# A change to a kernel

A Trainium2 kernel in Tile. Each change is traced through the code before it is run; then its result is given, and at the end why.

## The inputs

From the reference program:

~~~python
D_MODEL = 1024
BATCH = 1
SEQ = 256
DEPTH = 1
SSM_EXPAND = 2
D_INNER = SSM_EXPAND * D_MODEL
SSM_HEAD_DIM = 64
SSM_HEADS = D_INNER // SSM_HEAD_DIM
SSM_GROUPS = 4
D_STATE = 128
CONV_WIDTH = 4
SSD_CHUNK = 128
CONV_DIM = D_INNER + 2 * SSM_GROUPS * D_STATE
ATTN_HEADS = 16
KV_HEADS = 4
HEAD_DIM = 64
WINDOW = 128
N_EXPERTS = 32
TOP_K = 4
D_FF = D_MODEL
SWIGLU_LIMIT = 7.0
SWIGLU_ALPHA = 1.702
MOE_BLOCK = 256
N_BRANCHES = 2
LN_EPS = 1e-5
RMS_EPS = 1e-5
DEEPNORM_ALPHA = (2 * DEPTH) ** 0.25
DEEPNORM_BETA = (8 * DEPTH) ** -0.25
IN_SPLITS = (D_INNER, CONV_DIM, SSM_HEADS, ATTN_HEADS * HEAD_DIM, KV_HEADS * HEAD_DIM, KV_HEADS * HEAD_DIM, N_BRANCHES * D_MODEL)
IN_DIM = sum(IN_SPLITS)
V_SPLIT_INDEX = 5
kernel_name = 'hybrid_ssd_swa_moe_deepnorm'
~~~

The reference program's inputs, by name, type and shape:

~~~text
x: float32 [1, 256, 1024]
w_in: float32 [1, 1024, 8736]
conv_w: float32 [1, 4, 3072]
conv_b: float32 [1, 3072]
dt_bias: float32 [1, 32]
a_log: float32 [1, 32]
d_skip: float32 [1, 32]
ssm_norm_w: float32 [1, 2048]
w_ssm_out: float32 [1, 2048, 1024]
attn_sinks: float32 [1, 16]
w_attn_out: float32 [1, 1024, 1024]
b_gates: float32 [1, 2048]
w_mix_out: float32 [1, 1024, 1024]
ln1_g: float32 [1, 1024]
ln1_b: float32 [1, 1024]
w_router: float32 [1, 1024, 32]
b_router: float32 [1, 32]
w_gate_up: float32 [1, 32, 1024, 2048]
b_gate_up: float32 [1, 32, 2048]
w_down: float32 [1, 32, 1024, 1024]
b_down: float32 [1, 32, 1024]
ln2_g: float32 [1, 1024]
ln2_b: float32 [1, 1024]
~~~

## The kernel

This version passes the check below.

~~~python
import math
from contextlib import ExitStack
import concourse.bass as bass
import concourse.tile as tile
from concourse import mybir
from concourse._compat import with_exitstack
F = mybir.dt.float32
R = mybir.dt.float32r
I32 = mybir.dt.int32
AF = mybir.ActivationFunctionType
OP = mybir.AluOpType
AX = mybir.AxisListType
P = 128
D = 1024
NT = 256
KD = D // P
DI = 2048
NH = 32
NG = 4
NE = 32
CAP = 64
ALPHA = 2.0 ** 0.25
OFF_Z, OFF_XBC, OFF_DT, OFF_Q, OFF_K, OFF_V, OFF_G = 0, 2048, 5120, 5152, 6176, 6432, 6688
NEG = -1.0e30
NPAIR = 10
AH = 9
EXP_LN = "natural_log_exp_and_others"
EXP_TANH = "exp_and_others"
SILU = "silu_and_others"
OVER, AL = 27, 7
BIAS = 12 * 18 + 4
DT, DD, DE = 2, 4, 2
D3 = 4
L1 = 2
LG, LS = 1, 1
R1, R2 = 2.0, 2.0
SIDE = {"bank": 4, "xe": 1, "w4": 4}
TB = {"w1": 4, "w2": 3, "w4": 4}
@with_exitstack
def hybrid_layer(ctx, tc, x, w_in, conv_w, conv_b, dt_bias, a_log, d_skip, norm_w, w_ssm_out,
                 sinks, w_attn_out, b_gates, w_mix, ln1_g, ln1_b, w_router, b_router,
                 w_gate_up, b_gate_up, w_down, b_down, ln2_g, ln2_b, out, cap=CAP):
    nc = tc.nc
    ctx.enter_context(tc.manual_schedule())
    const = ctx.enter_context(tc.tile_pool(name="const", bufs=1))
    gran = ctx.enter_context(tc.tile_pool(name="gran", bufs=NPAIR))
    dram = ctx.enter_context(tc.tile_pool(name="dram", bufs=1, space=bass.MemoryType.DRAM))
    lone = ctx.enter_context(tc.tile_pool(name="lone", bufs=1))
    psum = ctx.enter_context(tc.tile_pool(name="psum", bufs=8, space=bass.MemoryType.PSUM))
    def ptile(name, dt=F):
        return gran.tile([P, 4096], dt, name=name, tag="g")
    def pair(name, dt=F):
        t = ptile(name, dt)
        return t[:, 0:2048], t[:, 2048:4096]
    def bank(name):
        return psum.tile([P, 512], F, name=name, tag="bank")
    def act(o, i, func=AF.Copy, **kw):
        return nc.scalar.activation(o, i, func, **kw)
    def tt(o, a, b, op):
        return nc.vector.tensor_tensor(o, a, b, op=op)
    def ts(o, a, s1, s2, op0, op1=None):
        if op1 is None:
            return nc.vector.tensor_scalar(o, a, s1, None, op0=op0)
        return nc.vector.tensor_scalar(o, a, s1, s2, op0=op0, op1=op1)
    def stt(o, a, s, b, op0, op1, **kw):
        return nc.vector.scalar_tensor_tensor(o, a, s, b, op0=op0, op1=op1, **kw)
    def mm(o, l, r, start, stop):
        return nc.tensor.matmul(o, l, r, start=start, stop=stop)
    def rows(ap, n, off=0):
        return bass.AP(tensor=ap.tensor, offset=ap.offset + off, ap=[[0, P], [1, n]])
    def sub_lo(lo, src, hi):
        tt(lo, src, hi.bitcast(F), OP.subtract)
    stream = []
    def add(ap, b):
        stream.append((ap, b))
    def w_cols(w, k0, nk, c0, nb):
        return w[0, k0 * P:(k0 + nk) * P, c0:c0 + nb].rearrange("(k p) n -> p k n", p=P)
    st = {"dma": 0, "split": 0, "la": 1}
    raws, splits = {}, {}
    single = lone.tile([P, 2048], F, name="single")
    ring = pair("ring")
    early, used, turn_ = {}, [-1, -1], [0]
    def load_raw(i, t):
        ap, nb = stream[i]
        t3 = t.rearrange("p (k n) -> p k n", n=nb)
        nk = 2048 // nb // len(halves(i))
        for k in range(len(halves(i))):
            nc.sync.dma_start(t3[:, k * nk:k * nk + nk], ap[:, k * nk:k * nk + nk])
        raws[i] = t
    def prefetch_raw():
        while st["dma"] < S_E:
            i = st["dma"]
            if i not in early:
                if used[turn_[0]] >= st["split"]:
                    break
                load_raw(i, ring[turn_[0]])
                used[turn_[0]] = i
                turn_[0] ^= 1
            st["dma"] += 1
    def load_early(*idx):
        for i, t in zip(idx, pair("ring")):
            early[i] = t
            load_raw(i, t)
    moe = [0]
    def prefetch(upto):
        while moe[0] < min(upto, len(stream) - S_E):
            m = moe[0]
            ap, nb = stream[S_E + m]
            t = ptile(f"w{m}").rearrange("p (k n) -> p k n", n=nb)
            last = S_E + m == len(stream) - 1
            for ks in (slice(0, 2), slice(2, 3), slice(3, 4)) if last else (slice(0, 4096 // nb),):
                nc.sync.dma_start(t[:, ks], ap[:, ks])
            raws[S_E + m] = t
            moe[0] += 1
    def halves(i):
        return [slice(0, 1024), slice(1024, 2048)] if i == 0 else [slice(0, 2048)]
    clock, due = [0], {}
    def later(d, fn):
        due.setdefault(clock[0] + d, []).append(fn)
    def run_due():
        for t in sorted(t for t in due if t <= clock[0]):
            for fn in due.pop(t):
                fn()
    def weights(i):
        prefetch_raw()
        split_ahead(i)
        prefetch_raw()
        nb = stream[i][1]
        return tuple(t.rearrange("p (k n) -> p k n", n=nb) for t in splits.pop(i))
    def expert_weights(n):
        m = n // 2
        prefetch(m + 1 + st["ahead"])
        t = raws[S_E + m]
        nk = t.shape[1] // 2
        return t[:, nk * (n % 2):nk * (n % 2) + nk].rearrange("p k (h n) -> p (k h) n", n=1024)
    def split_ahead(i):
        new = []
        while st["split"] <= min(i + st["la"], S_E - 1) and st["split"] in raws:
            j = st["split"]
            raw = raws.pop(j)
            hi, lo = pair(f"w{j}", R)
            for hs in halves(j):
                act(hi[:, hs], raw[:, hs])
                new.append((lo[:, hs], raw[:, hs], hi[:, hs]))
            splits[j] = (hi, lo)
            st["split"] += 1
        run_due()
        for lo, raw, hi in new:
            sub_lo(lo, raw, hi)
    def add_in(off, n):
        for j in range(n):
            add(w_cols(w_in, 0, 8, off + 256 * j, 256), 256)
    ORDER = ([("k", 0), ("v", 0)] + [("c", j) for j in (8, 9, 10, 11)]
             + [x_ for j in range(4) for x_ in (("q", j), ("c", 2 * j), ("c", 2 * j + 1))]
             + [("z", j) for j in range(4)] + [("g", j) for j in range(8)])
    for kind, j in ORDER:
        if kind == "z":
            for kh in range(2):
                add(w_cols(w_in, 4 * kh, 4, OFF_Z + 512 * j, 512), 512)
        else:
            off = {"c": OFF_XBC, "q": OFF_Q, "k": OFF_K, "v": OFF_V, "g": OFF_G}[kind]
            add(w_cols(w_in, 0, 8, off + 256 * j, 256), 256)
    S_AO = len(stream)
    for j in range(4):
        add(w_cols(w_attn_out, 0, 8, 256 * j, 256), 256)
    S_SO = len(stream)
    for j in range(4):
        for kh in range(2):
            add(w_cols(w_ssm_out, 8 * kh, 8, 256 * j, 256), 256)
    S_MIX = len(stream)
    for hf in range(2):
        for kh in range(2):
            add(w_cols(w_mix, 4 * kh, 4, 512 * hf, 512), 512)
    S_E = len(stream)
    slots = []
    for e in range(NE + 1):
        for kp in range(4 if e < NE else 0):
            slots.extend(("u", e, 2 * kp + j) for j in range(2))
            add(w_gate_up[0, e, 256 * kp:256 * (kp + 1)].rearrange("(p j) n -> p j n", j=2), 2048)
        for kp in range(2 if e else 0):
            slots.extend(("d", e - 1, 2 * kp + j) for j in range(2))
            add(w_down[0, e - 1, 512 * kp:512 * (kp + 1)].rearrange("(p j) n -> p j n", j=4), 1024)
    front = ExitStack()
    work = front.enter_context(tc.tile_pool(name="work", bufs=2))
    def w1(shape, name, dt=F):
        return work.tile(shape, dt, name=name, tag="w1", bufs=TB["w1"])
    def w2(shape, name):
        return work.tile(shape, F, name=name, tag="w2", bufs=TB["w2"])
    def w4(shape, name):
        return work.tile(shape, F, name=name, tag="w4", bufs=TB["w4"])
    def sm(name, n=64, dt=F):
        return work.tile([P, n], dt, name=name, bufs=1)
    def s64(name, shape=(P, 64), dt=F):
        return work.tile(list(shape), dt, name=name, tag="s64", bufs=6)
    xn3 = single.rearrange("p (c d) -> p c d", d=D)
    for c in range(2):
        nc.sync.dma_start(xn3[:, c], x[0, c * P:(c + 1) * P])
    for _ in range(2):
        prefetch_raw()
    wdt = w1([P, KD, 32], "wdt")
    nc.sync.dma_start(wdt, w_in[0, :, OFF_DT:OFF_DT + 32].rearrange("(k p) n -> p k n", p=P))
    cnat = w1([P, P], "cnat")
    nc.sync.dma_start(cnat[0:96], conv_w[0].rearrange("t (b p) -> (t b) p", p=P))
    nc.sync.dma_start(cnat[96:120], conv_b[0].rearrange("(b p) -> b p", p=P))
    dtb = work.tile([32, 1], F, name="dtb", bufs=1)
    nc.sync.dma_start(dtb, dt_bias[0].rearrange("(p o) -> p o", o=1))
    alog = sm("alog", 32)
    nc.sync.dma_start(alog, rows(a_log, 32))
    dsk = sm("dsk", 32)
    nc.sync.dma_start(dsk, rows(d_skip, 32))
    snk = sm("snk", 16)
    nc.sync.dma_start(snk, rows(sinks, 16))
    gnat = w2([16, P], "gnat")
    nc.sync.dma_start(gnat, b_gates[0].rearrange("(b p) -> b p", p=P))
    nc.scalar.preload_act_table_set(EXP_TANH)
    jp = w1([P, P], "jp")
    nc.gpsimd.iota(jp, pattern=[[1, P]], base=0, channel_multiplier=-1,
                   allow_small_or_imprecise_dtypes=True)
    ident = const.tile([P, P], F, name="ident")
    ts(ident, jp, 0.0, None, OP.is_equal)
    tle = sm("tle", P)
    ts(tle, jp, 0.0, None, OP.is_ge)
    tgt = sm("tgt", P)
    ts(tgt, jp, 0.0, None, OP.is_lt)
    slt = const.tile([P, P], F, name="slt")
    ts(slt, jp, 0.0, None, OP.is_gt)
    msk = sm("msk", 2 * P)
    ts(msk[:, 0:P], slt, NEG, None, OP.mult)
    ts(msk[:, P:2 * P], slt, 1.0, -NEG, OP.subtract, OP.mult)
    io64 = const.tile([P, 2, 64], F, name="io64")
    nc.gpsimd.iota(io64, pattern=[[0, 2], [1, 64]], base=0, channel_multiplier=0,
                   allow_small_or_imprecise_dtypes=True)
    if cap < 64:
        nc.vector.memset(io64[:, :, cap:], -5.0)
    xh, xl = (t.rearrange("p (k t) -> p k t", t=NT) for t in pair("x", R))
    xb = [bank(f"xt{kk}").rearrange("p (k c t) -> p k c t", k=2, c=2) for kk in range(4)]
    for kk in range(4):
        for k2 in range(2):
            nc.tensor.transpose(xb[kk][:, k2, 0], xn3[:, 0, (2 * kk + k2) * P:(2 * kk + k2 + 1) * P], ident)
    for kk in range(4):
        for k2 in range(2):
            nc.tensor.transpose(xb[kk][:, k2, 1], xn3[:, 1, (2 * kk + k2) * P:(2 * kk + k2 + 1) * P], ident)
        v = xb[kk].rearrange("p k c t -> p k (c t)")
        act(xh[:, 2 * kk:2 * kk + 2], v)
        sub_lo(xl[:, 2 * kk:2 * kk + 2], v, xh[:, 2 * kk:2 * kk + 2])
    tasks = []
    owed, pend = [0.0], [False]
    left = dict(SIDE)
    def need(d, when=None, **n):
        return clock[0] + d, when, n
    def done(**n):
        for k, v in n.items():
            left[k] += v
    def start(d, *gens):
        later(d, lambda: tasks.extend((t, next(t)) for t in gens))
    def advance():
        for i, (t, (at_, when, n)) in enumerate(tasks):
            if at_ > clock[0] or any(left[k] < v for k, v in n.items()) or (when and not when()):
                continue
            del tasks[i]
            for k, v in n.items():
                left[k] -= v
            try:
                tasks.insert(i, (t, next(t)))
            except StopIteration:
                pass
            return True
        return False
    def tick(end):
        clock[0] += 1
        if end:
            pend[0] = True
        else:
            run_due()
            side()
    def side():
        owed[0] = min(owed[0] + st.get("rate", 0), 4)
        while owed[0] >= 1 and advance():
            owed[0] -= 1
    def mm3(o, hi, lo, s, ah, al, first=True, last=True):
        for k in range(8):
            mm(o, hi[:, k, s], ah[:, k], first and k == 0, False)
            mm(o, hi[:, k, s], al[:, k], False, False)
        for k in range(8):
            mm(o, lo[:, k, s], ah[:, k], False, last and k == 7)
    nxt = [0]
    def take():
        nxt[0] += 1
        w = weights(nxt[0] - 1)
        if pend[0]:
            pend[0] = False
            side()
        return w
    def wstat(evac, delay=1):
        hi, lo = take()
        for b in range(2):
            o = bank("ws")[:, 0:NT]
            mm3(o, hi, lo, slice(b * P, (b + 1) * P), xh, xl)
            if delay:
                later(delay, lambda b=b, o=o: evac(b, o))
            else:
                evac(b, o)
            tick(b == 1)
    dtv, av, nega = sm("dtv"), sm("av"), sm("nega", 32)
    dtv3 = dtv.rearrange("p (c h) -> p c h", c=2)
    ccol = sm("ccol", 144)
    gcol = ccol[:, 128:144]
    dtT = w1([32, NT], "dtT")
    wdth, wdtl = w1([P, KD, 32], "wdth", R), w1([P, KD, 32], "wdtl", R)
    def dt_parts():
        act(wdth, wdt)
        sub_lo(wdtl, wdt, wdth)
    def dt_product():
        pdt = bank("pdt")
        for k in range(8):
            mm(pdt[0:32, 0:NT], wdth[:, k], xh[:, k], k == 0, False)
            mm(pdt[0:32, 0:NT], wdth[:, k], xl[:, k], False, False)
            mm(pdt[0:32, 0:NT], wdtl[:, k], xh[:, k], False, k == 7)
        pc = bank("pc")
        nc.tensor.transpose(pc[:, 0:120], cnat[0:120], ident[0:120, 0:120])
        nc.tensor.transpose(pc[:, 128:144], gnat, ident[0:16, 0:16])
        act(ccol[:, 0:120], pc[:, 0:120], scale=0.5)
        act(gcol, pc[:, 128:144], scale=0.5)
        ts(dtT, pdt[0:32, 0:NT], dtb[:, 0:1], None, OP.add)
    def dt_chain():
        pdn = bank("pdn")
        for c in range(2):
            nc.tensor.transpose(pdn[:, 32 * c:32 * c + 32], dtT[:, c * P:(c + 1) * P], ident[0:32, 0:32])
        dtr = s64("dtr")
        act(dtr, pdn[:, 0:64])
        u = s64("sp_u")
        act(u, dtr, AF.Abs)
        act(u, u, AF.Exp, scale=-1.0)
        act(nega, alog, AF.Exp)
        den = s64("sp_d")
        ts(den, u, 2.0, None, OP.add)
        nc.vector.reciprocal(den, den)
        s_ = s64("sp_s")
        tt(s_, u, den, OP.mult)
        s2 = s64("sp_s2")
        tt(s2, s_, s_, OP.mult)
        q_ = s64("sp_q")
        ts(q_, s2, 1.0 / 17.0, None, OP.mult)
        for n in (15, 13, 11, 9, 7, 5, 3):
            stt(q_, q_, 1.0 / n, s2, OP.add, OP.mult)
        stt(q_, q_, 1.0, s_, OP.add, OP.mult)
        ts(dtv, dtr, 0.0, None, OP.max)
        stt(dtv, q_, 2.0, dtv, OP.mult, OP.add)
        stt(av.rearrange("p (c h) -> p c h", c=2), dtv3, -1.0,
            nega[:, None, :].to_broadcast([P, 2, 32]), OP.mult, OP.mult)
    sz = pair("sz")
    BC = sz[1].rearrange("p (s g t) -> p s g t", s=2, g=4)
    qT, cb_t = pair("qcb")
    qT = qT.rearrange("p (b t) -> p b t", t=NT)
    xs = pair("xs")
    xd = pair("xd")
    def conv_block(blk, ps, dst):
        a = w1([P, NT], "cacc")
        w = [ccol[:, 24 * t + blk:24 * t + blk + 1] for t in range(4)]
        act(a, ps, AF.Identity, scale=w[3], bias=ccol[:, 96 + blk:97 + blk])
        def taps():
            for t in (2, 1, 0):
                n = NT - (3 - t)
                stt(a[:, 3 - t:], ps[:, 0:n], w[t], a[:, 3 - t:], OP.mult, OP.add)
        later(1, taps)
        later(2, lambda: act(dst, a, AF.Tanh))
        later(3, lambda: stt(dst, dst, 1.0, a, OP.add, OP.mult))
    def x_natural(j, xc):
        for c in range(2):
            pb = bank(f"xb{j}_{c}")
            for b in range(2):
                nc.tensor.transpose(pb[:, b * P:(b + 1) * P], xc[:, b, c * P:(c + 1) * P], ident)
            pv4 = pb[:, 0:256].rearrange("p (h d) -> p h d", d=64)
            hs = slice(4 * j, 4 * j + 4)
            cs = slice(256 * j, 256 * j + 256)
            tt(xs[c][:, cs].rearrange("p (h d) -> p h d", d=64), pv4,
               dtv3[:, c, hs].unsqueeze(2).to_broadcast([P, 4, 64]), OP.mult)
            tt(xd[c][:, cs].rearrange("p (h d) -> p h d", d=64), pv4,
               dsk[:, hs].unsqueeze(2).to_broadcast([P, 4, 64]), OP.mult)
    def conv(j):
        xc = w2([P, 2, NT], "xc") if j < 8 else None
        def ev(b, ps):
            if j >= 8:
                s, g = divmod(2 * j + b - 16, 4)
                conv_block(2 * j + b, ps, BC[:, s, g])
            else:
                conv_block(2 * j + b, ps, xc[:, b])
                if b:
                    later(5, lambda: x_natural(j, xc))
        wstat(ev, 0)
    cb_t = cb_t.rearrange("p (s g t) -> p s g t", s=4, g=4)
    Bn, cbm, c1 = cb_t[:, 0], [cb_t[:, 1], cb_t[:, 2]], cb_t[:, 3]
    eac, dte = sm("eac", 32), sm("dte", 32)
    ready = set()
    def prep():
        for c in range(2):
            yield need(1, bank=1)
            cs = slice(c * P, (c + 1) * P)
            pb = bank(f"cb{c}").rearrange("p (g t) -> p g t", g=4)
            for g in range(4):
                mm(pb[:, g], BC[:, 0, g, cs], BC[:, 1, g, cs], True, True)
            tt(cbm[c], pb, tle[:, None, :].to_broadcast([P, 4, P]), OP.mult)
            done(bank=1)
        yield need(1, bank=1)
        pb = bank("bnat").rearrange("p (g t) -> p g t", g=4)
        for g in range(4):
            nc.tensor.transpose(pb[:, g], BC[:, 0, g, 0:P], ident)
        act(Bn, pb)
        act(c1, BC[:, 1, :, P:2 * P])
        done(bank=1)
    acn = sm("acn")
    accd = dram.tile([64, P], F, name="accd")
    def decays():
        pa = bank("pacum")
        for c in range(2):
            mm(pa[:, 32 * c:32 * c + 32], tle, av[:, 32 * c:32 * c + 32], True, True)
        mm(pa[:, 64:96], tgt, av[:, 0:32], True, True)
        act(acn, pa[:, 0:64])
        act(eac, pa[:, 32:64], AF.Exp)
        act(dte, pa[:, 64:96], AF.Exp)
    def decay_rows():
        pr = bank("acT")
        nc.tensor.transpose(pr[0:64, 0:P], acn, ident)
        acT = w1([64, P], "acT")
        act(acT, pr[0:64, 0:P])
        nc.scalar.dma_start(accd, acT)
    def ssd(c, g):
        gcs = slice(512 * g, 512 * g + 512)
        yield need(0, w4=1, xe=1 - c)
        E = w4([P, 8, P], "E")
        r = 32 * c + 8 * g
        nc.gpsimd.dma_start(E, accd[r:r + 8].unsqueeze(0).to_broadcast([P, 8, P]))
        if c == 0:
            xe = w2([P, 512], "xe")
            nc.gpsimd.tensor_tensor(xe.rearrange("p (h d) -> p h d", d=64),
                                    xs[0][:, gcs].rearrange("p (h d) -> p h d", d=64),
                                    dte[:, 8 * g:8 * g + 8].unsqueeze(2).to_broadcast([P, 8, 64]), op=OP.mult)
        yield need(DE)
        for h in range(8):
            ts(E[:, h], E[:, h], acn[:, r + h:r + h + 1], 0.0, OP.subtract, OP.min)
        later(1, lambda: act(E, E, AF.Exp))
        later(2, lambda: tt(E, E, cbm[c][:, g, None, :].to_broadcast([P, 8, P]), OP.mult))
        yield need(1, (lambda: g in ready) if c else None, bank=1)
        if c == 0:
            pst = bank(f"st{g}")
            mm(pst, Bn[:, g], xe, True, True)
        else:
            po = bank(f"yo{g}")
            mm(po, c1[:, g], xs[0][:, gcs], True, True)
            def ev():
                tt(po.rearrange("p (h d) -> p h d", d=64), po.rearrange("p (h d) -> p h d", d=64),
                   eac[:, 8 * g:8 * g + 8].unsqueeze(2).to_broadcast([P, 8, 64]), OP.mult)
                tt(xd[1][:, gcs], po, xd[1][:, gcs], OP.add)
                done(bank=1)
            later(1, ev)
        yield need(2, bank=1)
        py = bank(f"yd{c}{g}")
        for h in range(8):
            mm(py[:, 64 * h:64 * h + 64], E[:, h], xs[c][:, 512 * g + 64 * h:512 * g + 64 * h + 64], True, True)
        def add_y():
            tt(xd[c][:, gcs], py, xd[c][:, gcs], OP.add)
            done(bank=1, w4=1)
            ready.add((c, g))
            if c == 0:
                act(xs[0][:, gcs], pst)
                later(1, lambda: ready.add(g))
                done(bank=1, xe=1)
        later(1, add_y)
    kv_t = single
    kT = kv_t[:, 0:1024].rearrange("p (s b t) -> p s b t", s=2, b=2)
    vn = kv_t[:, 1024:1536].rearrange("p (c n) -> p c n", c=2)
    att = {}
    def attention(kv, b):
        ns = 1 + b
        nk = ns * P
        srcs = [1, 0] if b else [0]
        yield need(0, bank=2, w4=1)
        sc = w4([P, 4, 256], "sc")
        pbs = [bank(f"s{kv}{b}{par}").rearrange("p (h n) -> p h n", h=2) for par in range(2)]
        for pr in range(2):
            for i, src in enumerate(srcs):
                for par in range(2):
                    rs = slice(64 * par, 64 * par + 64)
                    mm(pbs[par][:, pr, i * P:(i + 1) * P], qT[rs, 2 * kv + pr, b * P:(b + 1) * P],
                       kT[rs, (kv + par) % 2, kv // 2, src * P:(src + 1) * P], True, True)
        mx, es, sums = [work.tile([P, 4], F, name=n, bufs=4) for n in ("mx", "es", "sums")]
        def masked():
            for par in range(2):
                stt(sc[:, 2 * par:2 * par + 2, 0:nk], pbs[par][:, :, 0:nk], 0.125,
                    msk[:, None, 0:nk].to_broadcast([P, 2, nk]), OP.mult, OP.add)
            sv = snk[:, 4 * kv:4 * kv + 4].rearrange("p (a b) -> p b a", b=2)
            nc.vector.tensor_reduce(mx, sc[:, :, 0:nk], op=OP.max, axis=AX.X)
            mx2 = mx.rearrange("p (b a) -> p b a", b=2)
            tt(mx2, mx2, sv, OP.max)
            tt(es.rearrange("p (b a) -> p b a", b=2), sv, mx2, OP.subtract)
            ts(mx, mx, -1.0, None, OP.mult)
            done(bank=2)
        later(1, masked)
        yield need(2)
        for h in range(4):
            act(sc[:, h, 0:nk], sc[:, h, 0:nk], AF.Exp, bias=mx[:, h:h + 1], accum_out=sums[:, h:h + 1])
        act(es, es, AF.Exp)
        def scaled():
            tt(sums, sums, es, OP.add)
            nc.vector.reciprocal(sums, sums)
            nc.gpsimd.tensor_tensor(sc[:, :, 0:nk], sc[:, :, 0:nk],
                                    sums.unsqueeze(2).to_broadcast([P, 4, nk]), op=OP.mult)
        later(1, scaled)
        yield need(D3, bank=ns)
        pts = []
        for i in range(ns):
            pb = bank(f"pt{kv}{b}{i}").rearrange("p (h t) -> p h t", h=4)
            for h in range(4):
                nc.tensor.transpose(pb[:, h], sc[:, h, i * P:(i + 1) * P], ident)
            def ev(i=i, pb=pb):
                pt = sc.rearrange("p h n -> p (h n)")[:, 512 * i:512 * i + 512].rearrange("p (h t) -> p h t", h=4)
                act(pt, pb)
                pts.append(pt)
                done(bank=1)
            later(1, ev)
        yield need(2, bank=1)
        if "h" not in att:
            att["h"], att["l"] = (t.rearrange("p (b t) -> p b t", t=NT) for t in pair("att", R))
        po = bank(f"ao{kv}{b}")[:, 0:256].rearrange("p (r t) -> p r t", r=2)
        for i, src in enumerate(srcs):
            for par in range(2):
                mm(po[64 * par:64 * par + 64], vn[:, src, 64 * kv:64 * kv + 64], pts[i][:, 2 * par:2 * par + 2],
                   i == 0, i == ns - 1)
        oh = att["h"][:, 2 * kv:2 * kv + 2, b * P:(b + 1) * P]
        ol = att["l"][:, 2 * kv:2 * kv + 2, b * P:(b + 1) * P]
        def parts_():
            act(oh, po)
            sub_lo(ol, po, oh)
            done(bank=1, w4=1)
        later(1, parts_)
    def rstd(dst, var, n, scale, eps, tag):
        v, y, t = [work.tile([P, n], F, name=x_ + tag, tag=x_, bufs=2) for x_ in ("rs_v", "rs_y", "rs_t")]
        ts(v, var, scale, eps, OP.mult, OP.add)
        act(y, v, AF.Ln)
        act(y, y, AF.Exp, scale=-0.5)
        def newton():
            tt(t, y, y, OP.mult)
            tt(t, t, v, OP.mult)
            ts(t, t, -0.5, 1.5, OP.mult, OP.add)
            tt(dst, y, t, OP.mult)
        return newton
    ss, rst = sm("ss", 8), sm("rst", 8)
    yT = {}
    def gated():
        for g in range(4):
            for c in range(2):
                yield need(0, lambda: (c, g) in ready and ("z", g) in ready)
                v, w, k = xd[c][:, 512 * g:512 * g + 512], sz[c][:, 512 * g:512 * g + 512], 4 * c + g
                stt(v, v, 0.5, w, OP.mult, OP.mult)
                later(1, lambda v=v, w=w, k=k: act(w, v, AF.Square, accum_out=ss[:, k:k + 1]))
        yield need(1)
        nwb = sz[0]
        nc.scalar.dma_start(nwb, rows(norm_w, DI))
        nc.scalar.preload_act_table_set(EXP_LN)
        rstd(rst, ss, 8, 1.0 / 512, 1e-5, "z")()
        nc.scalar.preload_act_table_set(EXP_TANH)
        yield need(1)
        for g in range(4):
            gcs = slice(512 * g, 512 * g + 512)
            if g % 2 == 0:
                yT[g // 2] = [t.rearrange("p (b t) -> p b t", t=NT) for t in pair(f"yt{g}", R)]
            for c in range(2):
                stt(xd[c][:, gcs], xd[c][:, gcs], rst[:, 4 * c + g:4 * c + g + 1], nwb[:, gcs], OP.mult, OP.mult)
            for c in range(2):
                yield need(1, bank=1)
                pb = bank(f"yt{g}{c}").rearrange("p (b t) -> p b t", b=4)
                for b in range(4):
                    nc.tensor.transpose(pb[:, b], xd[c][:, 512 * g + b * P:512 * g + (b + 1) * P], ident)
                bs, cs = slice(4 * (g % 2), 4 * (g % 2) + 4), slice(c * P, (c + 1) * P)
                yh, yl = (t[:, bs, cs] for t in yT[g // 2])
                def ev(yh=yh, yl=yl, pb=pb):
                    act(yh, pb)
                    sub_lo(yl, pb, yh)
                    done(bank=1)
                later(1, ev)
        load_early(S_MIX, S_MIX + 1)
        prefetch(1)
    def mix_loads():
        xr = single.rearrange("p (c d) -> p c d", d=D)
        nc.sync.dma_start(xr, x[0].rearrange("(c p) d -> p c d", p=P))
        lnc = [w4([P, D], n) for n in ("lng", "lnb")]
        nc.sync.dma_start(lnc[0], rows(ln1_g, D))
        nc.sync.dma_start(lnc[1], rows(ln1_b, D))
        wr3 = w1([P, 8, 32], "wr")
        nc.sync.dma_start(wr3, w_router[0].rearrange("(k p) e -> p k e", p=P))
        br = w1([P, 32], "br")
        nc.sync.dma_start(br, rows(b_router, 32))
        return xr, lnc, wr3, br
    mixin = []
    st["la"], st["rate"] = L1, R1
    gts = []
    def part_dt():
        dt_product()
        later(1, dt_chain)
        later(DD, decays)
        later(DD + 1, decay_rows)
    for kind, j in ORDER:
        if kind == "c":
            conv(j)
            if j == 11:
                start(3, prep())
            elif j < 8 and j % 2:
                start(5, ssd(0, j // 2), ssd(1, j // 2))
        elif kind == "q":
            wstat(lambda b, ps, j=j: act(qT[:, 2 * j + b], ps))
            start(2, attention(j, 0), attention(j, 1))
        elif kind == "k":
            def ev(b, ps):
                act(kT[:, 0, b], ps)
                nc.vector.tensor_copy(kT[0:64, 1, b], ps[64:128])
                nc.vector.tensor_copy(kT[64:128, 1, b], ps[0:64])
            later(1, dt_parts)
            wstat(ev)
            later(DT, part_dt)
        elif kind == "g":
            if j == 0:
                st["la"] = LG
                gts.extend(t.rearrange("p (b t) -> p b t", t=NT) for t in pair("gate"))
            if j == 2:
                mixin.extend(mix_loads())
            def ev(b, ps, j=j):
                act(gts[j // 4][:, 2 * (j % 4) + b], ps, AF.Tanh, scale=0.5,
                    bias=gcol[:, 2 * j + b:2 * j + b + 1])
            wstat(ev)
        elif kind == "v":
            hi, lo = take()
            pv = bank("pv").rearrange("p (c n) -> p c n", c=2)
            for c in range(2):
                cs = slice(c * P, (c + 1) * P)
                for k in range(8):
                    mm(pv[:, c], xh[:, k, cs], hi[:, k], k == 0, False)
                    mm(pv[:, c], xl[:, k, cs], hi[:, k], False, False)
                    mm(pv[:, c], xh[:, k, cs], lo[:, k], False, k == 7)
                if c:
                    later(1, lambda: act(vn, pv))
                tick(c == 1)
        else:
            if j == 0:
                st["rate"] = R2
                start(0, gated())
            pz = [bank(f"z{j}_{c}") for c in range(2)]
            for kh in range(2):
                hi, lo = take()
                for c in range(2):
                    cs = slice(c * P, (c + 1) * P)
                    for k in range(4):
                        kk = 4 * kh + k
                        mm(pz[c], xh[:, kk, cs], hi[:, k], kk == 0, False)
                        mm(pz[c], xh[:, kk, cs], lo[:, k], False, False)
                        mm(pz[c], xl[:, kk, cs], hi[:, k], False, kk == 7)
                    if kh:
                        def ev(c=c, j=j, pz=pz):
                            v = sz[c][:, 512 * j:512 * j + 512]
                            act(v, pz[c], AF.Tanh, scale=0.5)
                            stt(v, v, 1.0, pz[c], OP.add, OP.mult)
                        later(1, ev)
                    tick(c == 1)
            later(2, lambda j=j: ready.add(("z", j)))
    bgn = [w4([32, D], f"bgn{i}") for i in range(2)]
    for i in range(2):
        nc.sync.dma_start(bgn[i], b_gate_up[0, :, D * i:D * i + D])
    mrg = gts[1]
    for n in range(4):
        hi, lo = take()
        for b in range(2):
            ps = bank(f"ya{n}{b}")[:, 0:NT]
            mm3(ps, hi, lo, slice(b * P, (b + 1) * P), att["h"], att["l"])
            later(1, lambda ps=ps, blk=2 * n + b: stt(mrg[:, blk], gts[1][:, blk], 1.0, ps, OP.add, OP.mult))
            tick(b == 1)
    bgu = const.tile([P, 16, 32], F, name="bgu")
    def bias_cols():
        pg = bank("pgu")
        for b in range(16):
            o = 512 * (b // 4 % 2) + b % 4
            nc.tensor.transpose(pg[:, 32 * b:32 * b + 32], bgn[b // 8][:, o:o + 509:4], ident[0:32, 0:32])
        pg3 = pg.rearrange("p (b e) -> p b e", e=32)
        act(bgu[:, 0:8], pg3[:, 0:8])
        ts(bgu[:, 8:16], pg3[:, 8:16], 1.0, None, OP.add)
    mh, ml = (t.rearrange("p (b t) -> p b t", t=NT) for t in pair("m", R))
    def merge(blk, ps):
        t = w1([P, NT], "mg")
        stt(t, gts[0][:, blk], 1.0, ps, OP.add, OP.mult)
        tt(mrg[:, blk], mrg[:, blk], t, OP.add)
        act(mh[:, blk], mrg[:, blk], scale=0.5)
        stt(ml[:, blk], mrg[:, blk], 0.5, mh[:, blk].bitcast(F), OP.mult, OP.subtract)
    st["la"] = LS
    for n in range(4):
        if n == 1:
            prefetch(2)
            nc.scalar.preload_act_table_set(EXP_LN)
        ps = [bank(f"yss{n}{b}")[:, 0:NT] for b in range(2)]
        for kh in range(2):
            hi, lo = take()
            if n == 3 and kh == 1:
                st["la"] = 2
            for b in range(2):
                mm3(ps[b], hi, lo, slice(b * P, (b + 1) * P), *yT[kh], kh == 0, kh == 1)
                if kh:
                    later(1, lambda b=b, n=n, ps=ps: merge(2 * n + b, ps[b]))
                tick(b == 1)
            if n == 0 and kh == 0:
                bias_cols()
    wm = []
    pm = [[bank(f"mix{c}{hf}") for hf in range(2)] for c in range(2)]
    def mix(c, q):
        hf, kh = divmod(q, 2)
        while len(wm) <= q:
            wm.append(take())
        hi, lo = wm[q]
        cs = slice(c * P, (c + 1) * P)
        for k in range(4):
            kk = 4 * kh + k
            mm(pm[c][hf], mh[:, kk, cs], hi[:, k], kk == 0, False)
            mm(pm[c][hf], mh[:, kk, cs], lo[:, k], False, False)
            mm(pm[c][hf], ml[:, kk, cs], hi[:, k], False, kk == 7)
    xr, lnc, wr3, br = mixin
    bst = work.tile([P, 2, 2, 6], F, name="bst", bufs=1)
    def resid(c, hf):
        hs = slice(512 * hf, 512 * hf + 512)
        stt(xr[:, c, hs], xr[:, c, hs], ALPHA, pm[c][hf], OP.mult, OP.add)
        nc.vector.bn_stats(bst[:, c, hf], xr[:, c, hs])
    hn = xr
    hT = [None, None]
    po = [[None, None], [None, None]]
    gw = const.tile([P, 2, 32], F, name="gw")
    posm = const.tile([P, 2, 32], F, name="posm")
    ia = const.tile([P, P], F, name="ia")
    ones = const.tile([P, P], F, name="ones")
    lg, mk = (const.tile([P, 2, 32], F, name=n) for n in ("lg", "mk"))
    nm, sw = (const.tile([P, 2], F, name=n) for n in ("nm", "sw"))
    rp, ex = s64("rp").rearrange("p (c e) -> p c e", c=2), gw
    t8 = s64("t8")[:, 0:16].rearrange("p (c e) -> p c e", c=2)
    ts(ia, ident, ALPHA, None, OP.mult)
    nc.vector.memset(ones, 1.0)
    def norm_scale(bs, tag):
        mv = work.tile([P, 2], F, name="mv" + tag, tag="mv", bufs=2)
        nc.vector.bn_aggr(mv, bs)
        r = work.tile([P, 1], F, name="rr" + tag, tag="rr", bufs=2)
        newton = rstd(r, mv[:, 1:2], 1, 1.0, 1e-5, tag)
        return lambda: newton() or (mv[:, 0:1], r)
    def norm_half(dst, src, mean, r, gb, hs):
        stt(dst, src, mean, gb[0][:, hs], OP.subtract, OP.mult)
        stt(dst, dst, r, gb[1][:, hs], OP.mult, OP.add)
    def norm(dst, src, bs, gb, tag):
        mean, r = norm_scale(bs, tag)()
        for hf in range(2):
            hs = slice(512 * hf, 512 * hf + 512)
            norm_half(dst[:, hs], src[hf], mean, r, gb, hs)
    def turn(c):
        hT[c] = w4([P, 8, P], f"hT{c}")
        for k4 in range(2):
            pb = bank(f"ht{c}{k4}").rearrange("p (k t) -> p k t", k=4)
            for k in range(4):
                nc.tensor.transpose(pb[:, k], hn[:, c, (4 * k4 + k) * P:(4 * k4 + k + 1) * P], ident)
            act(hT[c][:, 4 * k4:4 * k4 + 4], pb)
    pl = [None, None]
    def logits(c):
        pl[c] = bank(f"lg{c}")[:, 0:32]
        for k in range(8):
            mm(pl[c], hT[c][:, k], wr3[:, k], k == 0, k == 7)
    def top(c):
        tt(lg[:, c], pl[c], br, OP.add)
        nc.vector.max(t8[:, c], lg[:, c])
        ts(nm[:, c:c + 1], t8[:, c, 0:1], -1.0, None, OP.mult)
        nc.vector.memset(t8[:, c, 4:8], 3.0e38)
        nc.vector.match_replace(rp[:, c], t8[:, c], lg[:, c], -3.0e38)
        ts(mk[:, c], rp[:, c], -2.9e38, None, OP.is_le)
    pp = bank("pos").rearrange("p (c e) -> p c e", e=32)
    G2 = const.tile([P, 2, 2, 64], F, name="G2")
    def place(c):
        mm(pp[:, c], slt, mk[:, c], c == 0, True)
        stt(posm[:, c], pp[:, c], 1.0, mk[:, c], OP.add, OP.mult)
        ts(posm[:, c], posm[:, c], -1.0, None, OP.add)
    def one_hot(j, c):
        tt(G2[:, c], io64, posm[:, c, 2 * j:2 * j + 2].unsqueeze(2).to_broadcast([P, 2, 64]), OP.is_equal)
    def soft(c):
        act(ex[:, c], lg[:, c], AF.Exp, bias=nm[:, c:c + 1])
        stt(ex[:, c], ex[:, c], 1.0, mk[:, c], OP.mult, OP.mult, accum_out=sw[:, c:c + 1])
        nc.vector.reciprocal(sw[:, c:c + 1], sw[:, c:c + 1])
        ts(gw[:, c], ex[:, c], sw[:, c:c + 1], None, OP.mult)
    def residual(c):
        for hf in range(2):
            po[c][hf] = bank(f"out{c}{hf}")
            hs = slice(512 * hf, 512 * hf + 512)
            mm(po[c][hf], ia, hn[:, c, hs], True, False)
    def first_norm(c):
        norm(hn[:, c], [xr[:, c, 0:512], xr[:, c, 512:1024]], bst[:, c].rearrange("p a b -> p (a b)"), lnc, f"l1{c}")
    run_due()
    st["la"] = 4
    split_ahead(S_MIX)
    prefetch(4)
    mix(0, 0)
    mix(0, 1)
    resid(0, 0)
    prefetch(5)
    mix(1, 0)
    prefetch(6)
    mix(1, 1)
    resid(1, 0)
    prefetch(7)
    mix(0, 2)
    mix(0, 3)
    resid(0, 1)
    mix(1, 2)
    first_norm(0)
    mix(1, 3)
    resid(1, 1)
    prefetch(10)
    turn(0)
    first_norm(1)
    logits(0)
    residual(0)
    top(0)
    turn(1)
    place(0)
    one_hot(0, 0)
    logits(1)
    mm(pp[:, 1], ones, mk[:, 0], True, False)
    residual(1)
    top(1)
    place(1)
    one_hot(0, 1)
    nxt_moe = nxt[0]
    assert nxt_moe == S_E
    cnt = const.tile([1, 1], F, name="cnt")
    cnti = const.tile([1, 1], I32, name="cnti")
    gwT, bd = [], []
    def count_rows():
        mm(pp[:, 2], ones, mk[:, 0], True, False)
        mm(pp[:, 2], ones, mk[:, 1], False, True)
        nc.vector.tensor_reduce(cnt, pp[0:1, 2], op=OP.max, axis=AX.X)
        nc.vector.tensor_copy(cnti, cnt)
    def load_bd():
        bd.append(mo.tile([32, D], F, name="bd", bufs=1))
        nc.gpsimd.dma_start(bd[0], b_down[0])
    def gates_turned(n):
        pgt = bank("gwT")
        for c in range(2):
            nc.tensor.transpose(pgt[0:32, c * P:(c + 1) * P], gw[:, c], ident)
        gwT.append(mo.tile([P, NT], F, name="S", bufs=2))
        at(n + 1, lambda: act(gwT[0][0:32], pgt[0:32, 0:NT]))
    def bias_down():
        for c in range(2):
            for hf in range(2):
                mm(po[c][hf], gwT[0][0:32, c * P:(c + 1) * P], bd[0][:, 512 * hf:512 * hf + 512], False, False)
    front.close()
    mo = ctx.enter_context(tc.tile_pool(name="mo", bufs=2))
    more = ctx.enter_context(tc.tile_pool(name="more", bufs=2))
    st["ahead"] = AH
    XG, acts, hgs = {}, {}, {}
    events = {}
    def at(n, fn, pre=True):
        events.setdefault((n, pre), []).append(fn)
    def fire(n, pre):
        for fn in events.pop((n, pre), []):
            fn()
    def gather(n, j):
        if n is not None:
            one_hot(j, 0)
            one_hot(j, 1)
        XG[j] = more.tile([P, 2, 8, 64], F, name=f"xg{j}", tag="xg")
        def unit(kq, n):
            pb = bank(f"xg{j}{kq}").rearrange("p (q n) -> p q n", q=4)
            for k in range(4):
                o = 256 * (2 * kq + k // 2) + k % 2
                for c in range(2):
                    mm(pb[:, k], hn[:, c, o:o + 255:2], G2[:, c], c == 0, c == 1)
            ev = lambda: act(XG[j][:, :, 4 * kq:4 * kq + 4].rearrange("p e q s -> p q e s"),
                             pb.rearrange("p q (e s) -> p q e s", e=2))
            ev() if n is None else at(n + 1, ev)
        for kq, o in enumerate((1, 4)):
            if n is None:
                unit(kq, None)
            else:
                at(n + o, lambda kq=kq, o=o: unit(kq, n + o), pre=False)
    def done_u(n, e, banks):
        gu, T = [], []
        def evac():
            for hf in range(2):
                t = mo.tile([P, 512], F, name="gu", bufs=2)
                if hf:
                    nc.vector.tensor_copy(t, banks[hf])
                else:
                    act(t, banks[hf])
                gu.append(t)
        def turned():
            g = mo.tile([P, 8, 64], F, name="hg", bufs=1)
            t = mo.tile([P, 8, 64], F, name="hl", bufs=1)
            for hf in range(2):
                pb = bank(f"tu{e}{hf}").rearrange("p (b s) -> p b s", b=4)
                for b in range(4):
                    nc.tensor.transpose(pb[:, b], gu[hf][:, b:b + 509:4], ident)
                bs = slice(4 * hf, 4 * hf + 4)
                tt(g[:, bs], pb[:, :, 0:64], bgu[:, 4 * hf:4 * hf + 4, e:e + 1].to_broadcast([P, 4, 64]), OP.add)
                tt(t[:, bs], pb[:, :, 64:128],
                   bgu[:, 8 + 4 * hf:12 + 4 * hf, e:e + 1].to_broadcast([P, 4, 64]), OP.add)
            ts(g, g, 7.0, None, OP.min)
            ts(t, t, 8.0, -6.0, OP.min, OP.max)
            T.extend((g, t))
        def gated_unit():
            g, t = T
            act(g, g, AF.Silu, scale=1.702)
            a = mo.tile([P, 8, 64], F, name="ac", bufs=2)
            stt(a, g, 1.0 / 1.702, t, OP.mult, OP.mult)
            acts[e] = a
            if e == NE - 1:
                nc.scalar.preload_act_table_set(EXP_LN)
        if e == OVER:
            evac()
            turned()
            gated_unit()
            overflow()
        else:
            at(n + 1, evac)
            at(n + 1, turned, pre=False)
            at(n + 2, gated_unit, pre=False)
    def scale_rows(n, e):
        gg = [mo.tile([P, 2, 64], F, name="gg", bufs=2) for c in range(2)]
        S = mo.tile([P, NT], F, name="S", bufs=2)
        for c in range(2):
            ts(gg[c], io64, posm[:, c, e:e + 1], gw[:, c, e:e + 1], OP.is_equal, OP.mult)
        def f():
            pb = bank(f"S{e}")[:, 0:NT]
            for c in range(2):
                nc.tensor.transpose(pb[:, c * P:(c + 1) * P], gg[c], ident)
            at(n + 2, lambda: act(S, pb))
        at(n + 1, f, pre=False)
        return S
    def done_d(n, e, b_, S):
        y = mo.tile([P, 512], F, name="y", bufs=2)
        last = e == NE - 1
        def f():
            for c in range(2):
                for hf in range(2):
                    rs = slice(64 * hf, 64 * hf + 64)
                    mm(po[c][hf], S[rs, c * P:(c + 1) * P], y[rs], False, last)
        if last:
            act(y, b_)
            f()
        else:
            at(n + 1, lambda: act(y, b_))
            at(n + 1, f, pre=False)
    def overflow():
        ns = (NT - cap) // 2
        def half(t, *shape):
            n = math.prod(shape)
            dims = " ".join("abc"[:len(shape)])
            return t[:, 0:n].rearrange(f"p ({dims}) -> p {dims}", **dict(zip("abc", shape)))
        tx, tg = pair("oxsg")
        tr, te = pair("oraw")
        xg, sg, raw, ev = half(tx, 2, 8, ns), half(tg, 2, 8, ns), half(tr, 2, 1024), half(te, 2, 1024)
        aa = xg
        bk = [bank(f"obk{i}") for i in range(4)]
        ios = half(tx[:, 16 * ns:], 2, ns)
        gs = half(tg[:, 16 * ns:], 2, 2, ns)
        Ss = half(mo.tile([P, 512], F, name="y", bufs=2), 2, NT)
        nc.gpsimd.iota(ios, pattern=[[ns, 2], [1, ns]], base=cap, channel_multiplier=0,
                       allow_small_or_imprecise_dtypes=True)
        def big(w, c0, lhs, e):
            for kp in range(4):
                if w is w_down:
                    rows_ = w[0, e, 512 * (kp // 2):512 * (kp // 2) + 512].rearrange("(p j) n -> p j n", j=4)
                    rows_ = rows_[:, 2 * (kp % 2):2 * (kp % 2) + 2]
                else:
                    rows_ = w[0, e, 256 * kp:256 * (kp + 1), c0:c0 + 1024].rearrange("(k p) n -> p k n", p=P)
                nc.gpsimd.dma_start(raw, rows_)
                for k in range(2):
                    for s in range(2):
                        for hf in range(2):
                            mm(bk[2 * s + hf][0:ns], lhs[:, s, 2 * kp + k], raw[:, k, 512 * hf:512 * hf + 512],
                               kp == 0 and k == 0, kp == 3 and k == 1)
            for s in range(2):
                for hf in range(2):
                    act(ev[0:ns, s, 512 * hf:512 * hf + 512], bk[2 * s + hf][0:ns])
        def flip(o, e, bias):
            for s in range(2):
                for b4 in range(2):
                    pb = bk[2 * s + b4][:, 0:4 * ns].rearrange("p (k n) -> p k n", n=ns)
                    for b in range(4):
                        f = 512 * b4 + b
                        nc.tensor.transpose(pb[:, b], ev[0:ns, s, f:f + 509:4], ident[0:ns, 0:ns])
                    tt(o[:, s, 4 * b4:4 * b4 + 4], pb,
                       bgu[:, bias + 4 * b4:bias + 4 * b4 + 4, e:e + 1].to_broadcast([P, 4, ns]), OP.add)
        def one_expert(e):
            for s in range(2):
                for c in range(2):
                    ts(gs[:, 0, c], ios[:, s], posm[:, c, e:e + 1], None, OP.is_equal)
                    ts(gs[:, 1, c], gs[:, 0, c], gw[:, c, e:e + 1], None, OP.mult)
                for k4 in range(2):
                    pb = bk[k4][:, 0:4 * ns].rearrange("p (k n) -> p k n", n=ns)
                    for k in range(4):
                        kk = slice((4 * k4 + k) * P, (4 * k4 + k + 1) * P)
                        for c in range(2):
                            mm(pb[:, k], hn[:, c, kk], gs[:, 0, c], c == 0, c == 1)
                    act(xg[:, s, 4 * k4:4 * k4 + 4], pb)
                for c in range(2):
                    nc.tensor.transpose(bk[2][0:ns, c * P:(c + 1) * P], gs[:, 1, c], ident)
                act(Ss[0:ns, s], bk[2][0:ns, 0:NT])
            big(w_gate_up, 0, xg, e)
            flip(sg, e, 0)
            ts(sg, sg, 7.0, None, OP.min)
            act(sg, sg, AF.Silu, scale=1.702)
            big(w_gate_up, 1024, xg, e)
            flip(aa, e, 8)
            ts(aa, aa, 8.0, -6.0, OP.min, OP.max)
            ts(sg, sg, 1.0 / 1.702, None, OP.mult)
            tt(aa, aa, sg, OP.mult)
            big(w_down, 0, aa, e)
            for s in range(2):
                for c in range(2):
                    for hf in range(2):
                        mm(po[c][hf], Ss[0:ns, s, c * P:(c + 1) * P], ev[0:ns, s, 512 * hf:512 * hf + 512],
                           False, False)
        cv = nc.values_load(cnti[0:1, 0:1], min_val=0, max_val=NT,
                            engines=[mybir.EngineType.Activation, mybir.EngineType.PE,
                                     mybir.EngineType.DVE, mybir.EngineType.Pool])
        with tc.If(cv > cap):
            for e in range(NE):
                one_expert(e)
    gather(None, 0)
    at(0, lambda: (soft(0), soft(1), nc.scalar.preload_act_table_set(SILU)), pre=False)
    at(4, count_rows, pre=False)
    at(BIAS - 40, load_bd, pre=False)
    at(BIAS, lambda: gates_turned(BIAS), pre=False)
    at(BIAS + 2, bias_down, pre=False)
    cur = None
    for n, (kind, e, kp) in enumerate(slots):
        fire(n, True)
        if kp == 0:
            cur = [bank(f"{kind}{e}{hf}") for hf in range(2 if kind == "u" else 1)]
            if kind == "u" and e % 2 and e + 1 < NE:
                gather(n, e // 2 + 1)
            if kind == "d":
                S = scale_rows(n, e)
            if kind == "u" and e == OVER - 2:
                st["ahead"] = AL
        w = expert_weights(n)
        if kind == "u":
            for hf in range(2):
                for h_ in range(2):
                    mm(cur[hf][64 * h_:64 * h_ + 64], XG[e // 2][:, e % 2, kp], w[:, h_, 512 * hf:512 * hf + 512],
                       kp == 0, kp == 7)
        else:
            for j in range(2):
                for hf in range(2):
                    mm(cur[0][64 * hf:64 * hf + 64], acts[e][:, 2 * kp + j], w[:, j, 512 * hf:512 * hf + 512],
                       kp == 0 and j == 0, kp == 3 and j == 1)
        fire(n, False)
        if kind == "u" and kp == 7:
            done_u(n, e, cur)
        elif kind == "d" and kp == 3:
            done_d(n, e, cur[0], S)
    lnd, res = (t.rearrange("p (s d) -> p s d", d=D) for t in pair("lnd"))
    lnd = [lnd[:, 0], lnd[:, 1]]
    nc.sync.dma_start(lnd[0], rows(ln2_g, D))
    nc.sync.dma_start(lnd[1], rows(ln2_b, D))
    work = mo
    bs = mo.tile([P, 2, 2, 6], F, name="bs2", bufs=1)
    scale = []
    for c in range(2):
        for hf in range(2):
            nc.vector.bn_stats(bs[:, c, hf], po[c][hf])
        scale.append(norm_scale(bs[:, c].rearrange("p a b -> p (a b)"), f"l2{c}"))
    for c in range(2):
        scale[c] = scale[c]()
        for hf in range(2):
            hs = slice(512 * hf, 512 * hf + 512)
            norm_half(res[:, c, hs], po[c][hf], *scale[c], lnd, hs)
            nc.sync.dma_start(out[0, c * P:(c + 1) * P, hs], res[:, c, hs])
_INS = ['x', 'w_in', 'conv_w', 'conv_b', 'dt_bias', 'a_log', 'd_skip', 'ssm_norm_w', 'w_ssm_out', 'attn_sinks',
        'w_attn_out', 'b_gates', 'w_mix_out', 'ln1_g', 'ln1_b', 'w_router', 'b_router', 'w_gate_up', 'b_gate_up',
        'w_down', 'b_down', 'ln2_g', 'ln2_b']
_OUTS = [((1, 256, 1024), 'float32')]
def kernel(**inputs):
    import numpy as _np
    import concourse.bacc as _bacc
    import concourse.tile as _tile
    from concourse import mybir as _mybir
    from concourse.bass_utils import run_bass_kernel_spmd as _run
    nc = _bacc.Bacc("TRN2", target_bir_lowering=False, num_devices=1)
    arrays, args = {}, []
    for name in _INS:
        a = _np.ascontiguousarray(inputs[name])
        arrays[f"in_{name}_dram"] = a
        args.append(nc.dram_tensor(f"in_{name}_dram", a.shape, _mybir.dt.from_np(a.dtype), kind="ExternalInput").ap())
    for i, (shape, dtype) in enumerate(_OUTS):
        dt = _mybir.dt.from_np(_np.dtype(dtype))
        args.append(nc.dram_tensor(f"out_{i}_dram", shape, dt, kind="ExternalOutput").ap())
    with _tile.TileContext(nc) as tc:
        hybrid_layer(tc, *args)
    r = _run(nc, [arrays], core_ids=[0])
    got = tuple(r.results[0][f"out_{i}_dram"] for i in range(len(_OUTS)))
    return got[0]
~~~

## The check

Each version is built for the chip and then run in the instruction-level simulator with its race detector on. The run must end, and the outputs must be finite and agree with the reference within bounds. A version can fail by a data race, a semaphore race, a deadlock, NaN or inf, wrong values, a read of memory that it has not written, or a refusal by the build. The simulator fills memory that was never written with NaN and refuses most reads of bytes that still belong to an earlier tile. Tile gives a tile its slot at its first write; tiles of one tag take their slots in the order in which the code first writes them, while other ready work may be reordered; a deadlock over slots is found when the kernel is built.

## Change 1, to the kernel above

~~~diff
--- before.py
+++ after.py
@@ -437,9 +437,9 @@
                                     dte[:, 8 * g:8 * g + 8].unsqueeze(2).to_broadcast([P, 8, 64]), op=OP.mult)
         yield need(DE)
         for h in range(8):
-            ts(E[:, h], E[:, h], acn[:, r + h:r + h + 1], 0.0, OP.subtract, OP.min)
-        later(1, lambda: act(E, E, AF.Exp))
-        later(2, lambda: tt(E, E, cbm[c][:, g, None, :].to_broadcast([P, 8, P]), OP.mult))
+            act(E[:, h], E[:, h], AF.Relu, scale=-1.0, bias=acn[:, r + h:r + h + 1])
+        act(E, E, AF.Exp, scale=-1.0)
+        later(1, lambda: tt(E, E, cbm[c][:, g, None, :].to_broadcast([P, 8, P]), OP.mult))
         yield need(1, (lambda: g in ready) if c else None, bank=1)
         if c == 0:
             pst = bank(f"st{g}")
@@ -695,9 +695,11 @@
             nc.scalar.preload_act_table_set(EXP_LN)
         ps = [bank(f"yss{n}{b}")[:, 0:NT] for b in range(2)]
         for kh in range(2):
+            if n == 3 and kh == 1:
+                st["la"] = 2
             hi, lo = take()
             if n == 3 and kh == 1:
-                st["la"] = 2
+                prefetch(3)
             for b in range(2):
                 mm3(ps[b], hi, lo, slice(b * P, (b + 1) * P), *yT[kh], kh == 0, kh == 1)
                 if kh:
~~~

### Trace

1. The diff, hunk by hunk.
 - `ssd`: eight `ts(E[:, h], ..., OP.subtract, OP.min)` become eight `act(..., AF.Relu, scale=-1.0, bias=acn[...])`. The Exp gains `scale=-1.0` and moves from `later(1)` to the same step; the multiply by `cbm` moves from `later(2)` to `later(1)`. Buffers: `E` (tag w4), `acn`, `cbm`.
 - `yss` loop: `st["la"] = 2` moves ahead of `take()` for n=3, kh=1, and `prefetch(3)` follows the take. Buffers: ring halves, tag `g` tiles, `raws`, `splits`.

2. Algebra of hunk 1. The old value is min(E − a, 0), then exp. The new value is relu(a − E) = −min(E − a, 0), and exp(−relu) is the same number. ACTIVATE computes func(scale·in + bias), so scale −1 with bias `acn[:, r+h]` gives a − E. Signs agree, and masked entries stay at exp(0)=1 before `cbm` zeroes them.

3. Operand legality. `acn` is a [P, 64] fp32 SBUF tile; its [P,1] column is a per-partition bias, the form that `bias=mx[:, h:h + 1]` uses. r+h reaches 32+24+7 = 63, within 64. `act` in place on E is elementwise. The Trainium skill's page on activation LUTs says relu is filler in every set, so Relu and Exp fit `exp_and_others`.
 Could EXP_LN or another set be active? `gated` switches only for `rstd`, and both sets hold exp and relu; the loads are placed by the build where needed.

4. Order of E accesses. The DMA into E was issued by gpsimd DE=2 ticks earlier; Tile tracks the write, so the first Relu waits. Relu to Exp on ScalarE is a tracked read-after-write. Is the multiply still emitted before the matmul on `E[:, h]`? The next yield is `need(1, ...)`, then `need(2, bank=1)`. With the multiply at clock t+1, the state product runs at t+1 or later and `py` at t+3 or later. `run_due` precedes `side()` in `tick`; on an end tick `take` runs `split_ahead`, whose `run_due` precedes `side()`. So the multiply is emitted before `py`'s matmuls.

5. Does the in-order ScalarE queue deadlock on the E DMA? The DMA needs `accd`, written by `nc.scalar.dma_start(accd, acT)` in `decay_rows`. The earliest ssd start is after conv 1 plus 5 ticks; part_dt is queued DT after "k", with decay_rows DD+1 = 5 ticks later, long before conv 0. Thus the ACT producer precedes the Relu in program order. The slot for E depends on earlier w4 readers (PE `py`, guarded by `w4=1` done), all emitted earlier. No cycle appears.

6. Hunk 2, stream indices. S_SO group has 8 entries; n=3, kh=1 takes index S_MIX−1. Earlier la is LS=1, so at take S_MIX−2, splits run to S_MIX−1. At take S_MIX−1 with la=1, splits reach S_MIX; now with la=2 they reach S_MIX+1. Both raws are present? `load_early(S_MIX, S_MIX + 1)` writes both ring halves in `gated`, long before; `raws` holds them.
 Does early loading clash with unsplit ring data? That is unchanged by the diff.

7. Slots of tag `g`, ten of 16 KiB. Allocations after the early pairs: the new pair w(S_MIX+1) gets its slot one take sooner, and `w2` moe tile earlier via `prefetch(3)`. Live near there: x, sz, qcb, xs, xd, gate, att, yt0, yt2, m, ring, splits, w tiles. With the tag full, each new tile waits for release of an old one; that is safe if the old one's last readers are emitted earlier.

8. Count of live ones at that take. `ring` is still used by raws S_MIX+2, +3. Live: ring(1), gate(1; `gts` read by merge to the end), m(1), yt0 and yt2 (2; `yT[1]` read at this very take), splits S_MIX−1, S_MIX, S_MIX+1 (3), moe w0, w1 (2). That totals 10: ring, gate, m, yt0, yt2, three splits, two moe. yt0's last reader is the n=3, kh=0 product, emitted already; so is split S_MIX−2's. So with yt0 released, nine are held.

9. Then `prefetch(3)` takes w2: the tenth, in yt0's slot or equal. It fits: {ring, gate, m, yt2, S_MIX−1, S_MIX, S_MIX+1, w0, w1, w2} = 10. All else (x, sz, xs, xd, qcb, att) had last readers before. Was x finished? Its last reader is the gate stage; att's is `ya`; sz's and xd's are in `gated`, whose last step calls `prefetch(1)`.

10. Next allocations: `split_ahead(S_MIX)` with la=4 splits S_MIX+2, S_MIX+3. `prefetch_raw` must load those before that: the break test is `used[turn] >= st["split"]`. Are they loaded earlier or later than before? The name `ring` hides a second tile: `load_early` calls `pair("ring")` again, so S_MIX and S_MIX+1 sit in a separate early slot.

11. Correction to steps 6, 8 and 9: the early pair adds one slot. At the moved split, held are ring, early, gate, m, yt2, splits S_MIX−1, S_MIX, S_MIX+1, w0, w1: exactly 10, since yt0 and split S_MIX−2 had their last matmuls emitted. Both subtractions then free early inside `split_ahead`, so w2 takes its slot: 10 again.
 For S_MIX+2 and S_MIX+3, the ring halves last held S_MIX−2 and S_MIX−1, both split by the previous take, so their DMAs are ahead of w2 on sync.

12. Afterwards `run_due()` emits the last merges; gate, yt2 and split S_MIX−1 end. Held: ring, m, S_MIX, S_MIX+1, w0–w2 = 7; two splits and w3 make 10. Those splits free ring for w4 at `prefetch(5)`. `prefetch(6)` follows `mix(1, 0)`, the last reader of split S_MIX. No slot waits on a later reader.

13. Weighing: the riskiest access is w2's DMA at a full tag; the `sub_lo` loop in `split_ahead`, emitted before `prefetch(3)`, frees the slot. The Relu rewrite is identical in value, and its multiply still precedes `py`. The forecast is a pass.

Verdict before the run: it passes the check (chance of passing: 90 in 100).

### Result

The version passed the check.

## Why change 1 passed

A near version produced NaN or inf:

~~~text
NonfiniteError: dt.float32@E_1215_set+768:[[1024, 128], [1, 128]]_acted has 4 nonfinite elements, 0.0244140625%
~~~

From that version to this one:

~~~diff
--- before.py
+++ after.py
@@ -409,5 +409,5 @@
         act(c1, BC[:, 1, :, P:2 * P])
         done(bank=1)
-    acn, acneg = sm("acn"), sm("acneg")
+    acn = sm("acn")
     accd = dram.tile([64, P], F, name="accd")
     def decays():
@@ -417,5 +417,4 @@
         mm(pa[:, 64:96], tgt, av[:, 0:32], True, True)
         act(acn, pa[:, 0:64])
-        ts(acneg, acn, -1.0, None, OP.mult)
         act(eac, pa[:, 32:64], AF.Exp)
         act(dte, pa[:, 64:96], AF.Exp)
@@ -439,6 +438,7 @@
         yield need(DE)
         for h in range(8):
-            act(E[:, h], E[:, h], AF.Exp, bias=acneg[:, r + h:r + h + 1])
-        later(1, lambda: stt(E, E, 1.0, cbm[c][:, g, None, :].to_broadcast([P, 8, P]), OP.min, OP.mult))
+            act(E[:, h], E[:, h], AF.Relu, scale=-1.0, bias=acn[:, r + h:r + h + 1])
+        act(E, E, AF.Exp, scale=-1.0)
+        later(1, lambda: tt(E, E, cbm[c][:, g, None, :].to_broadcast([P, 8, P]), OP.mult))
         yield need(1, (lambda: g in ready) if c else None, bank=1)
         if c == 0:
~~~

The rewrite could most easily have broken at the size of the exponent. For entries that `cbm` later zeroes, `E` minus `acn` can be positive, because `acn` holds cumulative sums of a negative `av`. The passing version clamps before the exponential: `AF.Relu, scale=-1.0, bias=acn[...]` gives max(acn − E, 0), and `act(E, E, AF.Exp, scale=-1.0)` then sees an argument of at most 0. Every result lies in [0, 1], and it equals the old exp(min(E − acn, 0)) up to rounding.

The near version ran `AF.Exp` with `bias=acneg` on the raw difference, and clamped only afterwards with `OP.min` in a `later(1)` step. The message names an activated view of `E`, 128 rows at stride 1024 and 128 columns, with 4 nonfinite elements: 4 of 16384 is 0.0244140625%. That shape is one `E[:, h]`, so the exponential itself produced them, most likely +inf by overflow.

The rule that an activation's result may not be nonfinite even on the way comes from the check and the message. The late `min` would probably have turned +inf into 1, but no run shows that; a chip was not run.

The second hunk holds because splits `S_MIX` and `S_MIX+1` read the early pair in that `take()`, which frees a tile of tag `g` before `prefetch(3)` writes its tile.

The trace in hindsight. The forecast was right. Step 2 decided it: the rectified form equals the old clamp and leaves masked entries at exp(0)=1, though it did not name the overflow that the near version met. Step 7 is false in "Live near there: x, sz, qcb, xs, xd", and in "att" of the same list: their last readers were already emitted, as step 9 says. Step 8 is false in "nine are held": the early pair was missed, and the count is ten, as step 11 recounts. Step 6 is false in "writes both ring halves": `load_early` writes a second pair of that name, as step 10 says. Step 9's list of ten stands, because the early pair is free by then, but its "in yt0's slot" is false: the two new splits take the slots of yt0 and of split `S_MIX-2`, and w2 takes the early pair's, as step 11 says. The pass settles that the slots suffice for the build.

To carry over. When a clamp is moved around an exponential, check that it still bounds the argument before the exponential, including entries that a later mask removes; a clamp afterwards leaves a nonfinite intermediate for the check to find.
